# A change to a kernel

A Trainium2 kernel in raw Bass. Each change is traced through the code before it is run; then its result is given, and at the end why.

## The inputs

From the reference program:

~~~python
D_MODEL = 1024
BATCH = 1
SEQ = 512
DEPTH = 2
N_MIXERS = 2
ALPHA = (2 * DEPTH) ** 0.25
BETA = (8 * DEPTH) ** -0.25
LN_EPS = 1e-5
N_A = (DEPTH + 1) // 2
N_B = DEPTH // 2
D_FF = 2816
ML_HEADS = 4
ML_DQK = D_MODEL // (2 * ML_HEADS)
ML_DV = D_MODEL // ML_HEADS
ML_QK = ML_HEADS * ML_DQK
ML_PROJ = 2 * ML_QK + 2 * D_MODEL + 4 * ML_HEADS
CHUNK = 64
HEAD_DIM = 64
N_Q_HEADS = D_MODEL // HEAD_DIM
N_KV_HEADS = 4
GROUP = N_Q_HEADS // N_KV_HEADS
WINDOW = 128
BLOCK = 128
AT_PROJ = (N_Q_HEADS + 2 * N_KV_HEADS) * HEAD_DIM
MASK_VALUE = -1e30
HG_HEADS = 4
HG_DIM = 128
HG_WIDTH = HG_HEADS * HG_DIM
HG_CHUNK = 64
NSA_HEADS = 8
NSA_KV_HEADS = 2
NSA_GROUP = NSA_HEADS // NSA_KV_HEADS
NSA_DIM = 64
NSA_WIDTH = NSA_HEADS * NSA_DIM
NSA_KV_WIDTH = NSA_KV_HEADS * NSA_DIM
CMP_LEN = 32
CMP_STRIDE = 16
CMP_HIDDEN = 256
SLC_LEN = 64
SLC_TOP = 16
SLC_QBLOCK = 32
WINDOW_2 = 512
SWA_QBLOCK = 128
N_BRANCH = 3
MIX_WIDTH = HG_WIDTH + NSA_WIDTH
ROPE_THETA = 10000.0
def setup_inputs(seed=0):
    out = dict(first_inputs(seed))
    for name, value in second_inputs(seed + 1).items():
        if name != "x":
            out[name + "_2"] = value
    return out
def setup_inputs(seed=0):
    import zlib
    import numpy as np
    out = dict(_drawn_inputs(seed))
    spreads = {}
    factors = {'ml_norm_g': 8.0,
     'at_sink': 8.0,
     'hg_lb_logits_2': 8.0,
     'q_gain_2': 7.082,
     'k_gain_2': 7.718,
     'cmp_pe_k_2': 7.852}
    for name, (base, spread) in spreads.items():
        noise = np.random.default_rng([zlib.crc32(name.encode()), seed]).standard_normal(out[name].shape)
        drawn = base * np.exp(spread * noise) if base else spread * noise
        out[name] = __import__('jax').numpy.asarray(drawn.astype(out[name].dtype))
    for name, factor in factors.items():
        out[name] = (out[name] * factor).astype(out[name].dtype)
    return out
~~~

## The kernel

This version passes the check below. Parts that the changes do not touch are left out, as marked.

~~~python
from contextlib import ExitStack
import numpy as np
import concourse.bass as bass
from concourse import mybir
P = 128
T = 512
D = 1024
KD = D // P
FF = 2816
KF = FF // P
ALPHA = 4 ** 0.25
LN_EPS = 1e-5
RMS_EPS = 1e-6
NEG = -1e30
UT = 8
NRAW = 4
NW = 4
AHEAD = 2
LAST = 4
ALU = mybir.AluOpType
ACT = mybir.ActivationFunctionType
AX = mybir.AxisListType.X
# ... lines 23 to 25 left out
ADD, SUB, MULT, MAX, MIN = ALU.add, ALU.subtract, ALU.mult, ALU.max, ALU.min
EXP, SQUARE, SQRT, COPY, IDENT, SILU, SIGM, LN, ABS = (
    ACT.Exp, ACT.Square, ACT.Sqrt, ACT.Copy, ACT.Identity, ACT.Silu, ACT.Sigmoid, ACT.Ln, ACT.Abs)
V_EPS = 0
V_GB = 4
V_MNG = 8
V_SINK = 16
V_LB = 32
V_HGN = 48
V_QG, V_KG = 50, 52
V_NM = 60
V_N = 76
R_LNG, R_LNB, R_NM, R_NF = 0, 6, 12, 14
# ... lines 39 to 77 left out
def table_spans():
    at, spans = 0, {}
    for k, v in lay_tables().items():
        spans[k] = (at, v.shape[1])
        at += v.shape[1]
    return spans, at
SPANS, TABLE_N = table_spans()
class Tally:
    def __init__(self, make):
        self.make, self.sems, self.value, self.n = make, {}, {}, {}
        self.known = False
    def sem(self, name):
        if name not in self.sems:
            self.sems[name] = self.make("s_" + name)
        return self.sems[name]
    def up(self, name, *key, by=1):
        self.n[name] = self.n.get(name, 0) + by
        self.value[name, key] = self.n[name]
        return self.sem(name), by
    def also(self, name, *key):
        self.value[name, key] = self.n[name]
    def at(self, name, *key):
        return self.sem(name), self.value[name, key] if self.known else 1
class Nothing:
    def go(self, *a, **k):
        return self
# ... lines 104 to 106 left out
def f32(ap):
    return ap.bitcast(F32)
def over(ap, n):
    return ap[:, None, :].broadcast_to([ap.shape[0], n, ap.shape[1]])
def along(ap, n):
    return ap[:, :, None].broadcast_to([ap.shape[0], ap.shape[1], n])
def blocks(ap, f=P):
    return ap.rearrange("p (i f) -> p i f", f=f)
PLAN = [("ffn_ln", 0), ("mlstm", 1), ("ffn_ln", 2), ("ffn_ln", 3), ("window", 4), ("ffn_ln", 5, V_NM), ("nsa", 0, R_NF),
        ("ffn_rms", R_NM + 1), ("nsa", 1, R_NF + 1), ("ffn_end",)]
WIN_ORDER = [h for t in range(8) for h in ((t % 4) + 8 * (t // 4), (t % 4) + 4 + 8 * (t // 4))]
NSA_ORDER = [h for t in range(4) for h in (t, 4 + t)]
class Chip:
    def __init__(self, nc, ctx, xin, xtin, wst, vec, row, tab, mats_in, out):
        self.nc, self.xin, self.xtin, self.wst, self.vec, self.row, self.tab = nc, xin, xtin, wst, vec, row, tab
        self.mats_in, self.out = mats_in, out
        self.tally = Tally(lambda name: ctx.enter_context(nc.semaphore(name)))
        self.up, self.at, self.also = self.tally.up, self.tally.at, self.tally.also
        sb = self.sb = lambda name, shape, dt=F32, scope=ctx: scope.enter_context(nc.sbuf_tensor(name, shape, dt))
        self.ps = ctx.enter_context(nc.psum_tensor("ps", [P, 8, 512], F32))
        self.raw = [sb(f"raw{i}", [P, UT * P]) for i in range(NRAW)]
        self.whi = [sb(f"whi{i}", [P, UT * P], F32R) for i in range(NW)]
        self.wlo = [sb(f"wlo{i}", [P, UT * P], F32R) for i in range(NW)]
        self.xr = sb("xr", [P, 4, D])
        self.xh = sb("xh", [P, KD, T], F32R)
        self.xl = sb("xl", [P, KD, T], F32R)
# ... lines 133 to 141 left out
    def begin(self):
        self.tally.n = {}
        self.nhi = self.nlo = 0
    def bank(self, i):
        return self.ps[:, i, :]
    def col(self, c, n=1):
        return self.vc[:, c:c + n]
    def tabs(self, first, last=None):
        return self.tab[:, SPANS[first][0]:sum(SPANS[last or first])]
    def hi(self, a, upto):
        while self.nhi <= min(upto, self.n_units - 1):
            u = self.nhi
            a.wait_ge(*self.at(f"raw{u % NRAW}", u))
            if u >= NW:
                a.wait_ge(*self.at("gemm", "unit", u - NW))
            a.activation(self.whi[u % NW][:, :], self.raw[u % NRAW][:, :], COPY).then_inc(*self.up("whi", u))
            self.nhi += 1
    def lo(self, v, upto):
        while self.nlo <= min(upto, self.n_units - 1):
            u = self.nlo
            v.wait_ge(*self.at("whi", u))
            v.tensor_tensor(self.wlo[u % NW][:, :], self.raw[u % NRAW][:, :], f32(self.whi[u % NW][:, :]), SUB).then_inc(*self.up("wlo", u))
            self.nlo += 1
    def fetch(self, s, u):
        if u >= NRAW:
            s.wait_ge(*self.at("wlo", u - NRAW))
        s.dma_start(self.raw[u % NRAW][:, :], self.wst[u, :, :]).then_inc(*self.up(f"raw{u % NRAW}", u, by=16))
    def stored(self, h, i):
        return self.rows[:, i // 2, T * (i % 2):T * (i % 2) + T] if h else self.tmp[i]
    def w(self, u, j, n=1):
        return self.whi[u % NW][:, j * P:(j + n) * P], self.wlo[u % NW][:, j * P:(j + n) * P]
    def three(self, t, out, u, j, xh, xl, first, last):
        wh, wl = self.w(u, j)
        t.matmul(out, wh, xh, start=first, stop=False)
        t.matmul(out, wh, xl, start=False, stop=False)
        return t.matmul(out, wl, xh, start=False, stop=last)
    def project(self, t, u, b, ks):
        if 0 in ks:
            t.wait_ge(*self.at("wlo", u))
        for k in ks:
            ins = self.three(t, self.bank(b), u, k, self.xh[:, k, :], self.xl[:, k, :], k == 0, k == KD - 1)
            if k == KD - 1:
                ins.then_inc(*self.up("gemm", "unit", u))
class Start:
    def __init__(self, c):
        self.c, self.xt = c, c.xr[:, :, :].rearrange("p i (a t) -> p (i a) t", t=T)
    def sync(self, s):
# ... lines 189 to 197 left out
        c.fetch(s, 3)
        s.wait_ge(*c.at("xl", "first", KD - 1))
        s.dma_start(c.xr[:, :, :], c.xin.rearrange("(i p) d -> p i d", p=P)).then_inc(*c.up("xrin", by=16))
    def scalar(self, a):
        c = self.c
        for k in range(KD):
            if k % 4 == 0:
                a.wait_ge(*c.at(f"xin{k // 4}"))
            a.activation(c.xh[:, k, :], self.xt[:, k, :], COPY).then_inc(*c.up("xh", "first", k))
            if k == 1:
                c.hi(a, 1)
        a.wait_ge(*c.at("vcin"))
    def vector(self, v):
        c = self.c
        for k in range(KD):
            v.wait_ge(*c.at("xh", "first", k))
            v.tensor_tensor(c.xl[:, k, :], self.xt[:, k, :], f32(c.xh[:, k, :]), SUB).then_inc(*c.up("xl", "first", k))
            if k == 1:
                c.lo(v, 1)
        v.wait_ge(*c.at("vcin"))
    def tensor(self, t):
        t.wait_ge(*self.c.at("resin"))
    def gpsimd(self, g):
        g.wait_ge(*self.c.at("vcin"))
class Norm:
    def __init__(self, c, n, kind, by, first, row=None, then=None):
        self.c, self.n, self.kind, self.by, self.row, self.then = c, n, kind, by, row, then
        self.banks = (first, 4 - first)
    def start(self, u0, k):
        self.u0, self.k = u0, k
        self.end = u0 + k
        return self
    def bank(self, h, i):
        return self.c.bank(self.banks[h] + i)
    def turned(self, i, h):
        return self.c.bank(self.banks[0] + (2 * (i % 2) + h if self.kind else i))
    def source(self, i, h):
        z = self.c.xr[:, i, :] if not self.kind or self.kind == "ln" and self.then is None else self.c.z[i % 2]
        return z[:, 4 * P * h:4 * P * h + 4 * P]
    def y_of(self, i, h):
        return "nyp" if h and i < 3 else "ny", self.n, i, h
    def unit(self, h, k):
        return self.u0 + h * self.k // 2 + k // 2
    def rows_s(self, s, done):
        c, n = self.c, self.n
        if done:
            s.wait_ge(*c.at(*done))
        if n and self.kind:
            s.wait_ge(*c.at("xl", n, 3, 1))
        for j in range({"ln": 2, "rms": 1, None: 0}[self.kind]):
            r = self.row + 6 * j
            s.dma_start(c.rows[:, j, :], c.row[r:r + 1, :].broadcast_to([P, D])).then_inc(*c.up("rows", n, by=16))
    def tile_t(self, t, h, k, i, xh, xl):
        c = self.c
        u, sl = self.unit(h, k), slice(i * P, i * P + P)
# ... lines 253 to 256 left out
        ins = t.matmul(b, xl[:, k, sl], wh, start=False, stop=k == self.k - 1)
        if k == self.k - 1:
            ins.then_inc(*c.up("gemm", "out", self.n, h, i))
        elif k % 2 and i == 3:
            ins.then_inc(*c.up("gemm", "unit", u))
        if k % 2 and i == 3:
            c.also("gemm", "unit", u)
    def tensor(self, t, xh, xl, ready):
        c, K = self.c, self.k
        for h in range(2):
            whole = K if h == 0 else K - 2 * LAST
            for k in range(whole):
                if k % 2 == 0:
                    t.wait_ge(*c.at("wlo", self.unit(h, k)))
                if h == 0:
                    t.wait_ge(*c.at(*ready(k)))
                if not self.kind and (h, k) == (1, 12):
                    for i in range(4):
                        self.turn_t(t, i, 0)
                for i in range(4):
                    self.tile_t(t, h, k, i, xh, xl)
        for i in range(4):
            for k in range(K - 2 * LAST, K):
                if i == 0 and k % 2 == 0:
                    t.wait_ge(*c.at("wlo", self.unit(1, k)))
                if i >= 2 and k == K - LAST and self.kind:
                    for j in range(2):
                        self.turn_t(t, i - 2, j)
                if i >= 1 and k == K - LAST and not self.kind:
                    self.turn_t(t, i - 1, 1)
                self.tile_t(t, 1, k, i, xh, xl)
        if not self.kind:
            self.turn_t(t, 3, 1)
    def turn_t(self, t, i, h):
        c, n = self.c, self.n
        if i == h == 0:
            t.wait_ge(*c.at("res", n, 0, 3))
        if not self.kind:
            t.wait_ge(*c.at("res", n, h, i))
            if h:
                t.wait_ge(*c.at("copied", 0, i))
        elif self.kind == "ln" and self.then is None:
            t.wait_ge(*c.at(*self.y_of(i, h)))
        else:
            t.wait_ge(*c.at("nz", n, i, h))
        if self.kind and i >= 2 and h == 0:
            t.wait_ge(*c.at("xl", n + 1, i - 2, 1))
        b, x = self.turned(i, h), self.source(i, h)
        for k in range(4):
            ins = t.transpose(b[:, k * P:k * P + P], x[:, k * P:k * P + P], c.ident)
        ins.then_inc(*c.up("turn", n, i, h))
    def lead_t(self, t, u0, banks):
        c, n = self.c, self.n
        def part(m, i0, i1):
            sl = slice(i0 * P, i1 * P)
            if i0 == 0:
                t.wait_ge(*c.at("wlo", u0 + m))
            t.wait_ge(*c.at("xl", n + 1, i1 - 1, 1))
            for k in range(KD):
                ins = c.three(t, banks[m][:, sl], u0 + m, k, c.xh[:, k, sl], c.xl[:, k, sl], k == 0, k == KD - 1)
            if i1 == 4:
                ins.then_inc(*c.up("gemm", "unit", u0 + m))
        for m in range(2):
            part(m, 0, 2)
            for h in range(2):
                self.turn_t(t, 2 + m, h)
        for i in (2, 3):
            part(0, i, i + 1)
            part(1, i, i + 1)
    def add_v(self, v, h, i):
        c, n = self.c, self.n
        x, st = c.xr[:, i, 4 * P * h:4 * P * h + 4 * P], c.st[:, i, :]
        v.wait_ge(*c.at("gemm", "out", n, h, i))
        if n == 0 and h == i == 0:
            v.wait_ge(*c.at("xrin"))
        v.scalar_tensor_tensor(out=x, in0=self.bank(h, i), scalar=self.by, in1=x, op0=MULT, op1=ADD).then_inc(*c.up("res", n, h, i))
        if self.kind == "ln":
            v.wait_ge(*c.at("res", n, h, i))
            v.bn_stats(st[:, 6 * h:6 * h + 6], x).then_inc(*c.up("nbn", n, h, i))
            if h:
                v.wait_ge(*c.at("nbn", n, 1, i))
                v.bn_aggr(st[:, 12:14], st[:, 0:12].rearrange("p (a n) -> p a n", n=6)).then_inc(*c.up("nmv", n, i))
        elif self.kind == "rms" and h == 0:
            v.wait_ge(*c.at("nsq", n, 0, i))
            v.tensor_scalar(st[:, 1:2], st[:, 0:1], 1.0 / D, RMS_EPS, MULT, ADD).then_inc(*c.up("nmv", n, i))
    def scale_v(self, v, i):
        c, n = self.c, self.n
        x, st = c.xr[:, i, :], c.st[:, i, :]
        H = lambda ap, h: ap[:, 4 * P * h:4 * P * h + 4 * P]
# ... lines 346 to 372 left out
    def low_v(self, v, i):
        c, n = self.c, self.n
        sl = slice(i * P, i * P + P)
        for h in range(2):
            b = self.turned(i, h)
            v.wait_ge(*c.at("xh", n + 1, i, h))
            if self.then is None:
                ins = v.tensor_tensor(c.xl[:, 4 * h:4 * h + 4, sl], blocks(b), f32(c.xh[:, 4 * h:4 * h + 4, sl]), SUB)
            else:
                for k in range(4):
                    j = 4 * h + k
                    ins = v.scalar_tensor_tensor(out=c.xl[:, j, sl], in0=b[:, k * P:k * P + P], scalar=c.col(self.then + j),
                                                 in1=f32(c.xh[:, j, sl]), op0=MULT, op1=SUB)
            ins.then_inc(*c.up("xl", n + 1, i, h))
    def vector(self, v):
        c, K, u0 = self.c, self.k, self.u0
# ... lines 389 to 398 left out
                c.lo(v, self.end + 1)
            self.add_v(v, 1, i)
            if self.kind:
                self.scale_v(v, i)
                if i == 1:
                    self.low_v(v, 0)
                if i == 2:
                    c.lo(v, self.end)
                    self.low_v(v, 1)
        if self.kind:
            c.lo(v, self.end + 2)
            self.low_v(v, 2)
            self.low_v(v, 3)
    def square_a(self, a, h, i):
        c, n = self.c, self.n
        if self.kind != "rms":
            return
        x, st = c.xr[:, i, 4 * P * h:4 * P * h + 4 * P], c.st[:, i, :]
        a.wait_ge(*c.at("res", n, h, i))
        if (h, i) != (0, 0):
            a.wait_ge(*c.at("nsq", n, h - (i == 0), (i - 1) % 4))
        a.activation(c.tmp[4], x, SQUARE, accum_out=st[:, 2 * h:2 * h + 1]).then_inc(*c.up("nsq", n, h, i))
    def root_a(self, a, i):
        c, n = self.c, self.n
        x, st = c.xr[:, i, :], c.st[:, i, :]
# ... lines 424 to 441 left out
    def high_a(self, a, i):
        c, n = self.c, self.n
        sl = slice(i * P, i * P + P)
        for h in range(2):
            b = self.turned(i, h)
            a.wait_ge(*c.at("turn", n, i, h))
            if self.then is None:
                ins = a.activation(c.xh[:, 4 * h:4 * h + 4, sl], blocks(b), COPY)
            else:
                for k in range(4):
                    j = 4 * h + k
                    ins = a.activation(c.xh[:, j, sl], b[:, k * P:k * P + P], COPY, scale=c.col(self.then + j))
            ins.then_inc(*c.up("xh", n + 1, i, h))
    def copy_a(self, a, h, i):
        c = self.c
        a.wait_ge(*c.at("turn", self.n, i, h))
        a.activation(c.stored(h, i), self.turned(i, h), COPY).then_inc(*c.up("copied", h, i))
    def scalar(self, a):
        c, K, u0 = self.c, self.k, self.u0
# ... lines 461 to 474 left out
                if self.kind:
                    self.high_a(a, 1)
                c.hi(a, self.end + 1)
            if self.kind:
                self.root_a(a, i)
                if i == 1:
                    self.high_a(a, 0)
            else:
                self.copy_a(a, 1, i)
        if self.kind:
            c.hi(a, self.end + 2)
            self.high_a(a, 2)
            self.high_a(a, 3)
    def pool_end(self):
        return ("nyp", self.n, 2, 1) if self.kind == "ln" else ("turn", self.n, 3, 1)
    def gpsimd(self, g):
        c, n = self.c, self.n
        if self.kind != "ln":
            return
        for i in range(3):
            x, st = c.xr[:, i, 4 * P:8 * P], c.st[:, i, :]
            if i == 0:
                g.wait_ge(*c.at("rows", n))
            g.wait_ge(*c.at("nrc", n, i))
            g.wait_ge(*c.at("ncg", n, i, 1))
            g.tensor_scalar(x, x, st[:, 15:16], 1.0, MULT, MULT).then_inc(*c.up("nyp", n, i, "scaled"))
            g.wait_ge(*c.at("nyp", n, i, "scaled"))
            g.tensor_tensor(x, x, c.rows[:, 1, 4 * P:8 * P], ADD).then_inc(*c.up("nyp", n, i, 1))
class Ffn:
    units = 2 * KF + KF
    def __init__(self, c, s, u0, before, nm, hh, hl):
        self.c, self.s, self.u0, self.before, self.hh, self.hl = c, s, u0, before, hh, hl
        self.nm = nm.start(u0 + 2 * KF, KF)
    def bank(self, j, i):
        return self.c.bank((2 * j + i) % 4 + (self.before.banks[1] if self.before and j < 2 else 0))
    def tensor(self, t):
        c, s, u0 = self.c, self.s, self.u0
        for j in range(KF):
            u = u0 + 2 * j
            if j == 0 and self.before:
                self.before.lead_t(t, u, (self.bank(0, 0), self.bank(0, 1)))
                continue
            for k in range(KD):
                if j == 0:
                    t.wait_ge(*c.at("xl", "first", k))
                for i in range(2):
                    if k == 0:
                        t.wait_ge(*c.at("wlo", u + i))
                        if j >= 2:
                            t.wait_ge(*(c.at("gated", s, j - 2) if i else c.at("silu", s, j - 2)))
                    ins = c.three(t, self.bank(j, i), u + i, k, c.xh[:, k, :], c.xl[:, k, :], k == 0, k == KD - 1)
                    if k == KD - 1:
                        ins.then_inc(*c.up("gemm", "unit", u + i))
        self.nm.tensor(t, self.hh, self.hl, lambda k: ("hl", s, k))
    def scalar(self, a):
        c, s, u0 = self.c, self.s, self.u0
        for j in range(KF):
            u = u0 + 2 * j
            c.hi(a, u + 1 + AHEAD)
            a.wait_ge(*c.at("gemm", "unit", u))
            if j >= 2:
                a.wait_ge(*c.at("gated", s, j - 2))
            a.activation(c.tmp[j % 2], self.bank(j, 0), SILU).then_inc(*c.up("silu", s, j))
            a.wait_ge(*c.at("gated", s, j))
            a.activation(self.hh[:, j, :], c.tmp[2 + j % 2], COPY).then_inc(*c.up("hh", s, j))
        self.nm.scalar(a)
    def vector(self, v):
        c, s, u0 = self.c, self.s, self.u0
        for j in range(KF):
# ... lines 544 to 546 left out
            v.wait_ge(*c.at("silu", s, j))
            v.wait_ge(*c.at("gemm", "unit", u + 1))
            if j >= 2:
                v.wait_ge(*c.at("hh", s, j - 2))
# ... lines 551 to 554 left out
    def gpsimd(self, g):
        self.nm.gpsimd(g)
class OutProj:
    units = KD
    def __init__(self, c, u0, ver, nm):
        self.c, self.u0, self.ver = c, u0, ver
        self.nm = nm.start(u0, KD)
    def tensor(self, t):
        c = self.c
        for k in range(KD):
            t.wait_ge(*c.at("xl", self.ver, k))
        self.nm.tensor(t, c.xh, c.xl, lambda k: ("xl", self.ver, k))
    def scalar(self, a):
        self.nm.scalar(a)
    def vector(self, v):
        self.nm.vector(v)
    def gpsimd(self, g):
        self.nm.gpsimd(g)
class Mlstm:
# ... lines 574 to 576 left out
        self.c, self.u0, self.before = c, u0, before
        def sb(name, shape):
            return c.sb("m" + name, shape, F32, scope)
# ... lines 580 to 585 left out
        self.att = sb("at", [P, 4 * 64])
# ... lines 587 to 600 left out
        def put(slot, chunk, *steps):
            chunk += 4 * slot
            place.setdefault(chunk, []).extend(steps)
# ... lines 604 to 625 left out
                put(s + 2, 2, ("mean", n // 2))
                put(s + 3, 1, ("var", n // 2))
        out = []
        for p in range(25):
            for q in range(4):
                out.append(("mm", p, q))
                out += place.pop(4 * p + q, [])
            out.append(("evac", p))
            if p >= 17:
                out.append(("gate", p - 17))
        return out + [x for k in sorted(place) for x in place[k]] + [("store", i) for i in range(8)]
    @staticmethod
    def keys(n, i):
        s = i if n % 2 == 0 else 3 - i
        return s, ((s * P, T) if n % 2 == 0 else (0, (s + 1) * P)), (((s + 1) * P, T) if n % 2 == 0 else (0, s * P))
    def tensor(self, t):
        c = self.c
        up, at = c.up, c.at
        for kind, *a in self.steps:
            if (kind, *a) in self.freed and self.freed[(kind, *a)]:
                t.wait_ge(*at(*self.freed[(kind, *a)]))
            if kind == "mm":
                p, q = a
                if p == q == 0:
                    self.before.lead_t(t, self.u0, (c.bank(0), c.bank(1)))
                if p < 2:
                    continue
                if q == 0:
                    t.wait_ge(*at("mev", p - 2))
                c.project(t, self.u0 + p, p % 2, range(2 * q, 2 * q + 2))
            elif kind == "vt":
                h, x = a
                t.wait_ge(*at("mev", 4 * h + 3 + x))
                for i in range(4):
                    ins = t.transpose(c.bank(7)[:, i * P:(i + 1) * P], self.vx[x][:, i * P:(i + 1) * P], c.ident)
                ins.then_inc(*up("mturn", h, x))
            elif kind == "at":
                t.wait_ge(*at("mrows"))
                for i in range(4):
                    ins = t.transpose(c.bank(7)[:, i * 64:(i + 1) * 64], self.fx[:, i * P:(i + 1) * P], c.ident[0:64, 0:64])
                ins.then_inc(*up("mturn", "at"))
            elif kind in ("bA", "bB"):
# ... lines 668 to 702 left out
                t.wait_ge(*at("msq", h, 1))
                t.matmul(c.bank(7), self.mean256, c.tmp[3], start=True, stop=False)
                t.matmul(c.bank(7), self.mean256, c.tmp[4], start=False, stop=True).then_inc(*up("mvar", h))
    def scalar(self, a_):
        c, a = self.c, a_
        up, at = c.up, c.at
        g, f, e1, e2 = c.tmp[0:4]
        for kind, *x in self.steps:
            if kind == "mm" and x[1] == 0:
                c.hi(a, self.u0 + x[0] + AHEAD)
            elif kind == "evac":
                p, = x
                b, name = c.bank(p % 2), self.names[p]
                h = (p - 1) // 4
                a.wait_ge(*at("gemm", "unit", self.u0 + p))
                if name == "g":
                    a.activation(g, b, IDENT, bias=c.col(V_GB)).then_inc(*up("mev", p))
                elif name[0] in "qk":
                    if h >= 2:
                        a.wait_ge(*at("mpv", 2 * (h - 2) + 1, 3))
                    dst = (self.q if name[0] == "q" else self.k)[h % 2]
                    a.activation(dst[:, :], b, COPY, scale=1.0 if name[0] == "q" else P ** -0.5).then_inc(*up("mev", p))
                elif name[0] in "vw":
                    i = "vw".index(name[0])
                    if h >= 1:
# ... lines 728 to 789 left out
    def fin_t(self, i):
        return self.c.tmp[i]
    def vector(self, v):
        c = self.c
        up, at = c.up, c.at
        g, f, e1, e2 = c.tmp[0:4]
        for kind, *x in self.steps:
# ... lines 797 to 834 left out
            elif kind == "qk":
# ... lines 836 to 839 left out
                if (n, i) >= (0, 2):
                    v.wait_ge(*at("mpv", *divmod(4 * n + i - 2, 4)))
                v.tensor_tensor(self.pt[i % 2][:, lo:hi], c.bank(2 + i % 2)[:, lo:hi], self.wt[i % 2][:, lo:hi], MULT).then_inc(*up("mp", n, i))
            elif kind == "fin":
                n, = x
# ... lines 845 to 872 left out
            elif kind == "store":
# ... lines 874 to 881 left out
                v.wait_ge(*at("xh", "m", i))
                v.tensor_tensor(c.xl[:, i, :], self.hs[:, i, :], f32(c.xh[:, i, :]), SUB).then_inc(*up("xl", "m", i))
    def gpsimd(self, g):
        c = self.c
        up, at = c.up, c.at
# ... lines 887 to 898 left out
    def tables(self, s, after):
        c = self.c
        s.wait_ge(*c.at(*after))
        s.dma_start(self.tb[:, :], c.tabs("mle", "mean256")).then_inc(*c.up("mtb", by=16))
class Window:
    units = 12 + KD
    blocks = [(t, i) for t in range(8) for i in range(4)]
    def __init__(self, c, u0, before, scope):
        self.c, self.u0, self.before = c, u0, before
        def sb(name, shape):
            return c.sb("w" + name, shape, F32, scope)
        self.q, self.k, self.vt = sb("q", [P, 8, T]), sb("k", [P, 2, T]), sb("v", [P, 4, 2 * P])
        self.dist, self.nsink = sb("d", [P, 3 * P]), sb("ns", [P, 16])
        self.sx = [sb(f"s{i}", [P, 2, 3 * P]) for i in range(2)]
        self.pp = [sb(f"p{i}", [P, 2, 3 * P]) for i in range(4)]
        self.pt = [sb(f"t{i}", [P, 2, 3 * P]) for i in range(2)]
        self.small = [sb(f"m{i}", [P, 16]) for i in range(3)]
    @staticmethod
    def near(i):
        return max(0, i - 1), min(3, i + 1)
    def tensor(self, t):
        c = self.c
        up, at = c.up, c.at
        self.before.lead_t(t, self.u0, (c.bank(0), c.bank(1)))
        for p in range(2, 12):
            if p >= 4:
                t.wait_ge(*at("wev", p - 4))
            c.project(t, self.u0 + p, p % 4, range(KD))
            if p in (4, 5):
                t.wait_ge(*at("wev", p - 2))
                for i in range(4):
                    ins = t.transpose(c.bank(p)[:, i * P:(i + 1) * P], c.tmp[p % 2][:, i * P:(i + 1) * P], c.ident)
                ins.then_inc(*up("wturn", "v", p - 4))
        for p in range(8, 12):
            t.wait_ge(*at("wev", p))
        t.wait_ge(*at("wvt", 1))
        n_units = len(self.blocks)
        for m in range(-1, n_units + 4):
            if m + 1 < n_units:
                n = m + 1
                x, i = self.blocks[n]
                j0, j1 = self.near(i)
                if n >= 2:
                    t.wait_ge(*at("wbias", n - 2))
                for g in range(2):
                    d = slice(64 * g, 64 * g + 64)
                    ins = t.matmul(c.bank(2 * (n % 2) + g)[:, 0:(j1 - j0 + 1) * P], self.q[d, x, i * P:(i + 1) * P],
                                   self.k[d, x // 4, j0 * P:(j1 + 1) * P], start=True, stop=True)
                ins.then_inc(*up("wqk", n))
            if 0 <= m - 4:
                n = m - 4
                x, i = self.blocks[n]
                j0, j1 = self.near(i)
                b = c.bank(6 + x % 2)
                t.wait_ge(*at("wpt", n))
                if i == 0 and x >= 2:
                    t.wait_ge(*at("xl", "w", x - 2))
                for g in range(2):
                    for j in range(j0, j1 + 1):
                        v0 = (x // 4) * P + 64 * g
                        ins = t.matmul(b[64 * g:64 * g + 64, i * P:(i + 1) * P], self.vt[:, j, v0:v0 + 64],
                                       self.pt[n % 2][:, g, (j - j0) * P:(j - j0 + 1) * P], start=j == j0, stop=j == j1)
                ins.then_inc(*up("wpv", n))
            if 0 <= m - 3 < n_units:
                n = m - 3
                j0, j1 = self.near(self.blocks[n][1])
                t.wait_ge(*at("wscale", n))
                if n:
                    t.wait_ge(*at("wpt", n - 1))
                for g in range(2):
                    for j in range(j1 - j0 + 1):
                        ins = t.transpose(c.bank(4 + g)[:, j * P:(j + 1) * P], self.pp[n % 4][:, g, j * P:(j + 1) * P], c.ident)
                ins.then_inc(*up("wturn", n))
    def scalar(self, a):
        c = self.c
        up, at = c.up, c.at
        for p in range(12):
            c.hi(a, self.u0 + p + AHEAD)
            a.wait_ge(*at("gemm", "unit", self.u0 + p))
            b = c.bank(p % 4)
            if p < 2:
                a.activation(self.k[:, p, :], b, COPY).then_inc(*up("wev", p))
            elif p < 4:
                a.activation(c.tmp[p % 2], b, COPY).then_inc(*up("wev", p))
            else:
                a.activation(self.q[:, p - 4, :], b, COPY, scale=0.125).then_inc(*up("wev", p))
        n_units = len(self.blocks)
        c.hi(a, self.u0 + 12 + AHEAD)
# ... lines 987 to 1013 left out
    def vector(self, v):
        c = self.c
        up, at = c.up, c.at
# ... lines 1017 to 1026 left out
        for m in range(n_units + 4):
# ... lines 1028 to 1055 left out
            if 0 <= m - 4:
                n = m - 4
                x, i = self.blocks[n]
                if i == 3:
                    v.wait_ge(*at("xh", "w", x))
                    v.tensor_tensor(c.xl[:, x, :], c.bank(6 + x % 2), f32(c.xh[:, x, :]), SUB).then_inc(*up("xl", "w", x))
    def gpsimd(self, g):
        c = self.c
        up, at = c.up, c.at
        for n, (x, i) in enumerate(self.blocks):
            j0, j1 = self.near(i)
            w, p, sm = (j1 - j0 + 1) * P, self.pp[n % 4], self.small[n % 3]
            g.wait_ge(*at("winv", n))
            for k in range(2):
                ins = g.tensor_scalar(p[:, k, 0:w], p[:, k, 0:w], sm[:, 2 + k:3 + k], 1.0, MULT, MULT)
            ins.then_inc(*up("wscale", n))
    def tables(self, s, after):
        c = self.c
        s.wait_ge(*c.at(*after))
        s.dma_start(self.dist[:, :], c.tabs("dist")).then_inc(*c.up("wtb", by=16))
def rings(steps, use):
    count, before, out = {}, {}, {}
    for kind, *a in steps:
        if kind in use:
            ring, release = use[kind]
            n = count[ring] = count.get(ring, -1) + 1
            b = ring[n % len(ring)]
            out[(kind, *a)] = b, before.get((ring, b))
            before[ring, b] = release(*a)
    return out
class Nsa:
    slots = ("hq0 hf0 hi0 hg0 ck cv k0 v0 hq1 hf1 hi1 hg1 k1 v1 gt hq2 hf2 hi2 hg2 q0 q1 hq3 hf3 hi3 hg3 H0 q2 q3 H1").split()
# ... lines 1088 to 1091 left out
        self.c, self.l, self.u0, self.before, self.after = c, l, u0, before, after
        early = ExitStack()
        def sb(name, shape, dt=F32, scope=scope):
            return c.sb(f"{name}{l}", shape, dt, scope)
        def ring(name, n, shape, scope=early):
            return [c.sb(f"{name}{l}{i}", shape, F32, scope) for i in range(n)]
# ... lines 1098 to 1118 left out
        self.unit, u = {}, u0
# ... lines 1120 to 1124 left out
        self.banks = rings(self.steps, {
            "lp": ((2, 3), lambda h, m: (*x("lk"), h, m)),
            "bp": ((2, 3), lambda h, i: (*x("bk"), h, i)),
            "turn": ((4,), lambda name: (*x("tok"), name)),
            "h1": ((4,), lambda ch: (*x("hid"), ch)),
            "h2": ((4,), lambda ch: (*x("hn"), "kc", "gain") if ch == 0 else (*x("vcp"),)),
# ... lines 1131 to 1146 left out
        place, at = {}, {name: i for i, name in enumerate(self.slots)}
        def put(slot, chunk, *steps):
            place.setdefault(4 * slot + chunk, []).extend(steps)
# ... lines 1150 to 1192 left out
    def tables(self, s, after):
        c, l = self.c, self.l
        s.wait_ge(*c.at(*after))
        s.dma_start(self.htb[:, :], c.tabs("lv16", "keep")).then_inc(*c.up("nhtb", l, by=16))
        s.dma_start(self.tb[:, :], c.tabs("le", "sin")).then_inc(*c.up("ntb", l, by=16))
        s.dma_start(self.mats[:, :, :], c.mats_in[l].rearrange("c p n -> p c n")).then_inc(*c.up("nmats", l, by=16))
    def half(self, m):
        return self.levels[m]
    def x_of(self, h, m, second=0):
        return self.hx[(self.of[h, m][0] + second) % 3]
    def x_before(self, e, h, m):
        n = self.of[h, m][0]
        for j in range(n, n + (2 if self.levels[m] == "b" else 1)):
            if j >= 3:
                e.wait_ge(*self.c.at("nqe", self.l, *self.taken[j - 3]))
                e.wait_ge(*self.c.at("nke", self.l, *self.taken[j - 3]))
    def e_of(self, h, m):
        order = [x for x in self.of if x[1] != 7]
        i = order.index((h, m))
        return i % 2, order[i - 2] if i >= 2 else None
    def tensor(self, t):
        c, l = self.c, self.l
        up, at = c.up, c.at
        seen = set()
        for step in self.steps:
            kind, *a = step
            if step in self.banks:
                b, before = self.banks[step]
                b = c.bank(b)
                if before:
                    t.wait_ge(*at(*before))
            table = {"hn2": "ntb", "vm": "nhtb", "h2": "nmats"}.get(kind)
            if table and table not in seen:
                seen.add(table)
                t.wait_ge(*at(table, l))
            if kind == "mm":
                p, q = a
                name = self.slots[p]
                u = self.unit[name]
                if p == q == 0:
                    self.before.lead_t(t, u, (c.bank(0), c.bank(1)))
                if p < 2:
                    continue
                if q == 0:
                    t.wait_ge(*at("nev", l, p - 2))
                if name[0] != "H":
                    c.project(t, u, p % 2, range(2 * q, 2 * q + 2))
                    continue
                if q == 0:
                    t.wait_ge(*at("nxx", l, int(name[1])))
                t.wait_ge(*at("wlo", u + q))
                o = c.bank(p % 2)[0:62, 0:2 * P]
                for k in range(4 * q, 4 * q + 4):
                    wh, wl = c.w(u + q, 2 * (k % 4), 2)
                    t.matmul(o, self.xxh[:, k, :], wh, start=k == 0, stop=False)
                    t.matmul(o, self.xxh[:, k, :], wl, start=False, stop=False)
                    ins = t.matmul(o, self.xxl[:, k, :], wh, start=False, stop=k == 15)
                ins.then_inc(*up("gemm", "unit", u + q))
            elif kind == "turn":
                name, = a
                t.wait_ge(*at("nev", l, self.slots.index(name)))
                for i in range(4):
                    if name == "gt":
# ... lines 1256 to 1278 left out
            elif kind == "bp":
                h, i = a
                j, _ = self.e_of(h, 8)
                K = lambda i: self.ke[j][:, i * P:(i + 1) * P]
                Q = lambda i: self.qe[j][:, i * P:(i + 1) * P]
# ... lines 1284 to 1288 left out
            elif kind == "val":
                h, = a
                t.wait_ge(*at("nlk", l, h, 7))
                t.wait_ge(*at("nbk", l, h, 1))
                t.wait_ge(*at("ntok", l, f"hi{h}"))
                off = {0: (0, 384), 1: (384, 640), 2: (640, 768)}
                for j in range(4):
# ... lines 1296 to 1314 left out
            elif kind == "h1":
                ch, = a
                t.wait_ge(*at("nev", l, self.slots.index(f"H{ch}")))
                for i in range(2):
                    ins = t.transpose(b[:, 64 * i:64 * i + 62], self.cc[0:62, ch, i * P:(i + 1) * P], c.ident[0:62, 0:62])
# ... lines 1320 to 1332 left out
    def scalar(self, a):
        c, l = self.c, self.l
        up, at = c.up, c.at
        a.wait_ge(*at("nlb", l, "d"))
        a.activation(self.lbs[:, 4:12], self.lbs[:, 4:12], EXP).then_inc(*up("nlbx", l))
        for step in self.steps:
            kind, *x = step
            if kind == "mm":
                p, q = x
                name = self.slots[p]
                if name[0] == "H":
                    c.hi(a, self.unit[name] + q + AHEAD)
                elif q == 0:
                    c.hi(a, self.unit[name] + AHEAD)
            elif kind == "evac":
                p, = x
                name, b = self.slots[p], c.bank(p % 2)
                a.wait_ge(*at("gemm", "unit", self.unit[name] + (3 if name[0] == "H" else 0)))
                if name[0] == "h":
                    h = int(name[2])
                    if name[1] in "qf" and h >= 2:
                        a.wait_ge(*at("nval", l, h - 2))
                    if name[1] == "q":
                        ins = a.activation(self.hq[h % 2][:, :], b, SILU)
                    elif name[1] == "f":
                        ins = a.activation(self.hb[h % 2][:, :], b, SIGM)
                    elif name[1] == "g":
                        ins = a.activation(self.hres[:, h, :], b, SILU)
                    else:
# ... lines 1362 to 1373 left out
                else:
# ... lines 1375 to 1378 left out
                    ins = a.activation(self.copy_of(name), b, COPY)
                ins.then_inc(*up("nev", l, p))
            elif kind == "fl":
                h, = x
# ... lines 1383 to 1419 left out
            elif kind == "hn1":
# ... lines 1421 to 1428 left out
                else:
                    a.wait_ge(*at("nev", l, self.slots.index(name)))
                    src = self.copy_of(name)
                a.activation(c.tmp[2][:, 0:n], src, SQUARE).then_inc(*up("hsq", l, name))
# ... lines 1433 to 1456 left out
    def tmp0_before(self, e, name):
        order = ["hi0", "v0", "hi1", "v1", "gt", "hi2", "hi3"]
        if order.index(name):
            e.wait_ge(*self.c.at("nturn", self.l, order[order.index(name) - 1]))
    def copy_of(self, name):
        return self.c.tmp[1] if name in ("k0", "q0", "q2") else self.t6
    def hn_before(self, name):
        order = [s[1] for s in self.steps if s[0] == "hn1"]
        i = order.index(name)
        return order[i - 1] if i else None
    def vector(self, v):
        c, l = self.c, self.l
        up, at = c.up, c.at
# ... lines 1470 to 1496 left out
        for step in self.steps:
# ... lines 1498 to 1505 left out
            elif kind == "evac" and self.slots[x[0]][:2] == "hf":
                p, = x
                h = int(self.slots[p][2])
                b = self.hb[h % 2][:, :]
                v.wait_ge(*at("nev", l, p))
                v.tensor_scalar(b, b, cs[7][:, h:h + 1], cs[6][:, h:h + 1], MULT, ADD).then_inc(*up("nhf", l, h, "f"))
                v.wait_ge(*at("nhf", l, h, "f"))
# ... lines 1513 to 1529 left out
            elif kind == "lm" and self.half(x[1]):
# ... lines 1531 to 1535 left out
                if m == 0:
                    v.wait_ge(*at("nev", l, self.slots.index(f"hq{h}")))
                v.tensor_tensor(self.qe[i][:, :], self.hq[h % 2][:, :], self.x_of(h, m), MULT).then_inc(*up("nqe", l, h, m))
            elif kind == "lk":
# ... lines 1540 to 1568 left out
            elif kind == "vm":
# ... lines 1570 to 1574 left out
                v.wait_ge(*at("nho", l, h, "num"))
                v.wait_ge(*at("nev", l, self.slots.index(f"hg{h}")))
                v.scalar_tensor_tensor(out=self.hres[:, h, :], in0=c.tmp[4], scalar=c.col(V_HGN + l), in1=self.hres[:, h, :],
                                       op0=MULT, op1=MULT).then_inc(*up("nho", l, h))
# ... lines 1579 to 1622 left out
            elif kind == "cmp":
                ch, = x
                v.wait_ge(*at("nev", l, self.slots.index("ckcv"[2 * ch:2 * ch + 2])))
                if ch:
                    v.wait_ge(*at("nev", l, self.slots.index("H0")))
                    v.wait_ge(*at("nxx", l, 0))
                for g in range(2):
# ... lines 1630 to 1642 left out
            elif kind == "store":
                h, = x
                v.wait_ge(*at("xh", f"n{l}", h))
                v.tensor_tensor(c.xl[:, h, :], self.hres[:, h, :], f32(c.xh[:, h, :]), SUB).then_inc(*up("xl", f"n{l}", h))
        self.attend_v(v)
    def gpsimd(self, g):
        c, l = self.c, self.l
        up, at = c.up, c.at
# ... lines 1651 to 1683 left out
    def attend_t(self, t):
        c, l = self.c, self.l
        up, at = c.up, c.at
# ... lines 1687 to 1697 left out
        for m in range(n_units + 3):
# ... lines 1699 to 1717 left out
            if 0 <= m - 3:
# ... lines 1719 to 1724 left out
                if i == 0 and g == 0 and x >= 2:
                    t.wait_ge(*at("xl", f"n{l}", 4 + x - 2))
                t.wait_ge(*at("apt0", l, n))
                t.wait_ge(*at("apt1", l, n))
# ... lines 1729 to 1745 left out
    def attend_a(self, a):
        c, l = self.c, self.l
        up, at = c.up, c.at
        nmx, sm = self.st1[:, 8:40], self.st1[:, 40:72]
        a.wait_ge(*at("xl", f"n{l}", 3))
        a.wait_ge(*at("ntok", l, "vc"))
        c.hi(a, self.u0 + 35 + AHEAD)
# ... lines 1753 to 1786 left out
    def attend_v(self, v):
        c, l = self.c, self.l
        up, at = c.up, c.at
# ... lines 1790 to 1805 left out
        for hf in range(2):
# ... lines 1807 to 1816 left out
            v.wait_ge(*at("ac", l, hf, "gate"))
            v.tensor_tensor(p3, p3, along(s, 31), MULT).then_inc(*up("ac", l, hf, "part"))
            v.wait_ge(*at("ac", l, hf, "part"))
            for u in range(4):
# ... lines 1821 to 1847 left out
                    v.tensor_tensor(c.xl[:, 4 + x, :], c.bank(6 + x % 2), f32(c.xh[:, 4 + x, :]), SUB).then_inc(*up("xl", f"n{l}", 4 + x))
# ... lines 1849 to 1855 left out
    def attend_g(self, g):
        c, l = self.c, self.l
        up, at = c.up, c.at
        for n, (x, _, i) in enumerate(self.pairs):
            w, p, s = (i + 1) * P, self.pp[n % 4], self.small[n % 3]
            g.wait_ge(*at("ainv", l, n))
            for br in range(2):
                ins = g.tensor_scalar(p[:, br, 0:w], p[:, br, 0:w], s[:, 2 + br:3 + br], 1.0, MULT, MULT)
            ins.then_inc(*up("ascale", l, n))
# ... lines 1865 to 1870 left out
        u, n, ffns, nm, rows, tables, after = 0, 0, 0, None, {}, {}, None
# ... lines 1872 to 1902 left out
        def tensor_program(t):
            start.tensor(t)
            for stage in stages:
                stage.tensor(t)
        def scalar_program(a):
            c.nhi = 0
            start.scalar(a)
            for stage in stages:
                stage.scalar(a)
        def vector_program(v):
            c.nlo = 0
            start.vector(v)
            for stage in stages:
                stage.vector(v)
        def gpsimd_program(g):
            start.gpsimd(g)
            for stage in stages:
                stage.gpsimd(g)
# ... lines 1921 to 1935 left out
        nothing = Nothing()
# ... lines 1937 to 1942 left out
        def _(e):
            sync_program(e)
        @block.tensor
        def _(e):
            tensor_program(e)
        @block.vector
        def _(e):
            vector_program(e)
        @block.scalar
        def _(e):
            scalar_program(e)
        @block.gpsimd
        def _(e):
            gpsimd_program(e)
def columns(w, cols=None):
    w = np.asarray(w)
    if cols is None:
        cols = np.arange(w.shape[1])
    cols = np.asarray(cols)
    picked = w[:, np.maximum(cols, 0)]
    if (cols < 0).any():
        picked[:, cols < 0] = 0
    k, n = picked.shape
    return picked.reshape(k // P, P, n // P, P).transpose(2, 0, 1, 3).reshape(-1, P, P)
def rows_of(w):
    w = np.asarray(w)
    k = w.shape[0] // P
    return w.reshape(k, P, 2, 4, P).transpose(2, 0, 3, 1, 4).reshape(-1, P, P)
def head_pairs(order, dim=64):
    return np.concatenate([np.arange(h * dim, (h + 1) * dim) for h in order])
def stream(inp, plan):
    parts = []
    def ffn(w_in, w_out):
        w = columns(w_in).reshape(2, KF, KD, P, P)
        parts.append(w.transpose(1, 0, 2, 3, 4).reshape(-1, P, P))
        parts.append(rows_of(w_out))
# ... lines 1979 to 1982 left out
        elif step[0] in ("ffn_rms", "ffn_end"):
# ... lines 1984 to 2018 left out
def vectors(inp):
    v = np.zeros((P, V_N), np.float32)
    def put(at, a):
        a = np.asarray(a).reshape(-1, P)
        v[:, at:at + a.shape[0]] = a.T
    v[:, V_EPS] = LN_EPS / ALPHA ** 2
    v[:, V_EPS + 1] = RMS_EPS
    for q, at in enumerate((0, 64, 32, 96)):
# ... lines 2027 to 2029 left out
    for l in range(2):
        put(V_LB + 4 * l, inp["hg_lb_logits_2"][l])
        v[:, V_HGN + l] = inp["hg_gnorm_2"][l]
        v[:, V_QG + l] = np.tile(inp["q_gain_2"][l], 2)
        for b in range(3):
            v[:, V_KG + 4 * l + b] = np.tile(inp["k_gain_2"][l, b], 2)
    put(V_NM, inp["norm_mix_2"])
    return v
def small_mats(inp):
    m = np.zeros((2, 2, P, 32 + 128), np.float32)
    for l in range(2):
        for i, n in enumerate("kv"):
            m[l, i, :, :32] = np.tile(inp[f"cmp_pe_{n}_2"][l].T, (2, 1))
            m[l, i, :, 32:] = inp[f"cmp_w2_{n}_2"][l].reshape(2, P, 64).transpose(1, 0, 2).reshape(P, 128)
    return m
def arrange(inp, plan, x):
    t = lay_tables()
    x = np.asarray(x).reshape(T, D)
    return {
        "in_x": np.ascontiguousarray(x),
        "in_xt": np.ascontiguousarray(x.T),
        "in_w": stream(inp, plan),
        "in_vec": vectors(inp),
        "in_row": np.concatenate([np.asarray(inp[k], np.float32).reshape(-1, D) for k in ("ln_g", "ln_b", "norm_mix_2", "norm_ffn_2")]),
        "in_tab": np.concatenate([t[k] for k in SPANS], axis=1),
        "in_mat": small_mats(inp),
    }
def kernel(**inputs):
# ... lines 2058 to 2064 left out
    args = [nc.dram_tensor(k, a.shape, _mybir.dt.float32, kind="ExternalInput").ap() for k, a in arrays.items()]
    args.append(nc.dram_tensor("out_0", [D, T], _mybir.dt.float32, kind="ExternalOutput").ap())
# ... lines 2067 to 2070 left out
~~~

## The check

Each version is built for the chip and then run in the instruction-level simulator with its race detector on. The run must end, and the outputs must be finite and agree with the reference within bounds. A version can fail by a data race, a semaphore race, a deadlock, NaN or inf, wrong values, a read of memory that it has not written, or a refusal by the build. The simulator fills memory that was never written with NaN and refuses most reads of bytes that still belong to an earlier tile.

## Change 1, to the kernel above

~~~diff
--- before.py
+++ after.py
@@ -307,22 +307,19 @@
         ins.then_inc(*c.up("turn", n, i, h))
     def lead_t(self, t, u0, banks):
         c, n = self.c, self.n
-        def part(m, i0, i1):
-            sl = slice(i0 * P, i1 * P)
-            if i0 == 0:
-                t.wait_ge(*c.at("wlo", u0 + m))
-            t.wait_ge(*c.at("xl", n + 1, i1 - 1, 1))
-            for k in range(KD):
-                ins = c.three(t, banks[m][:, sl], u0 + m, k, c.xh[:, k, sl], c.xl[:, k, sl], k == 0, k == KD - 1)
-            if i1 == 4:
-                ins.then_inc(*c.up("gemm", "unit", u0 + m))
-        for m in range(2):
-            part(m, 0, 2)
-            for h in range(2):
-                self.turn_t(t, 2 + m, h)
-        for i in (2, 3):
-            part(0, i, i + 1)
-            part(1, i, i + 1)
+        for i in range(2):
+            sl = slice(2 * i * P, 2 * i * P + 2 * P)
+            t.wait_ge(*c.at("xl", n + 1, 2 * i + 1, 1))
+            for m in range(4):
+                if i == 0:
+                    t.wait_ge(*c.at("wlo", u0 + m))
+                for k in range(KD):
+                    ins = c.three(t, banks[m][:, sl], u0 + m, k, c.xh[:, k, sl], c.xl[:, k, sl], k == 0, k == KD - 1)
+                if i:
+                    ins.then_inc(*c.up("gemm", "unit", u0 + m))
+                elif m < 2:
+                    for h in range(2):
+                        self.turn_t(t, 2 + m, h)
     def add_v(self, v, h, i):
         c, n = self.c, self.n
         x, st = c.xr[:, i, 4 * P * h:4 * P * h + 4 * P], c.st[:, i, :]
@@ -408,6 +405,7 @@
         if self.kind:
             c.lo(v, self.end + 2)
             self.low_v(v, 2)
+            c.lo(v, self.end + 3)
             self.low_v(v, 3)
     def square_a(self, a, h, i):
         c, n = self.c, self.n
@@ -484,6 +482,7 @@
         if self.kind:
             c.hi(a, self.end + 2)
             self.high_a(a, 2)
+            c.hi(a, self.end + 3)
             self.high_a(a, 3)
     def pool_end(self):
         return ("nyp", self.n, 2, 1) if self.kind == "ln" else ("turn", self.n, 3, 1)
@@ -511,8 +510,9 @@
         c, s, u0 = self.c, self.s, self.u0
         for j in range(KF):
             u = u0 + 2 * j
-            if j == 0 and self.before:
-                self.before.lead_t(t, u, (self.bank(0, 0), self.bank(0, 1)))
+            if j < 2 and self.before:
+                if j == 0:
+                    self.before.lead_t(t, u, [self.bank(m // 2, m % 2) for m in range(4)])
                 continue
             for k in range(KD):
                 if j == 0:
@@ -635,6 +635,9 @@
                 out.append(("gate", p - 17))
         return out + [x for k in sorted(place) for x in place[k]] + [("store", i) for i in range(8)]
     @staticmethod
+    def bank(p):
+        return p if p < 4 else p % 2
+    @staticmethod
     def keys(n, i):
         s = i if n % 2 == 0 else 3 - i
         return s, ((s * P, T) if n % 2 == 0 else (0, (s + 1) * P)), (((s + 1) * P, T) if n % 2 == 0 else (0, s * P))
@@ -647,12 +650,12 @@
             if kind == "mm":
                 p, q = a
                 if p == q == 0:
-                    self.before.lead_t(t, self.u0, (c.bank(0), c.bank(1)))
-                if p < 2:
+                    self.before.lead_t(t, self.u0, [c.bank(m) for m in range(4)])
+                if p < 4:
                     continue
                 if q == 0:
                     t.wait_ge(*at("mev", p - 2))
-                c.project(t, self.u0 + p, p % 2, range(2 * q, 2 * q + 2))
+                c.project(t, self.u0 + p, self.bank(p), range(2 * q, 2 * q + 2))
             elif kind == "vt":
                 h, x = a
                 t.wait_ge(*at("mev", 4 * h + 3 + x))
@@ -712,7 +715,7 @@
                 c.hi(a, self.u0 + x[0] + AHEAD)
             elif kind == "evac":
                 p, = x
-                b, name = c.bank(p % 2), self.names[p]
+                b, name = c.bank(self.bank(p)), self.names[p]
                 h = (p - 1) // 4
                 a.wait_ge(*at("gemm", "unit", self.u0 + p))
                 if name == "g":
@@ -919,10 +922,9 @@
     def tensor(self, t):
         c = self.c
         up, at = c.up, c.at
-        self.before.lead_t(t, self.u0, (c.bank(0), c.bank(1)))
-        for p in range(2, 12):
-            if p >= 4:
-                t.wait_ge(*at("wev", p - 4))
+        self.before.lead_t(t, self.u0, [c.bank(m) for m in range(4)])
+        for p in range(4, 12):
+            t.wait_ge(*at("wev", p - 4))
             c.project(t, self.u0 + p, p % 4, range(KD))
             if p in (4, 5):
                 t.wait_ge(*at("wev", p - 2))
@@ -1221,6 +1223,8 @@
                 b = c.bank(b)
                 if before:
                     t.wait_ge(*at(*before))
+                elif kind in ("lp", "bp"):
+                    t.wait_ge(*at("nev", l, 3))
             table = {"hn2": "ntb", "vm": "nhtb", "h2": "nmats"}.get(kind)
             if table and table not in seen:
                 seen.add(table)
@@ -1230,8 +1234,8 @@
                 name = self.slots[p]
                 u = self.unit[name]
                 if p == q == 0:
-                    self.before.lead_t(t, u, (c.bank(0), c.bank(1)))
-                if p < 2:
+                    self.before.lead_t(t, u, [c.bank(m) for m in range(4)])
+                if p < 4:
                     continue
                 if q == 0:
                     t.wait_ge(*at("nev", l, p - 2))
@@ -1346,7 +1350,7 @@
                     c.hi(a, self.unit[name] + AHEAD)
             elif kind == "evac":
                 p, = x
-                name, b = self.slots[p], c.bank(p % 2)
+                name, b = self.slots[p], c.bank(p if p < 4 else p % 2)
                 a.wait_ge(*at("gemm", "unit", self.unit[name] + (3 if name[0] == "H" else 0)))
                 if name[0] == "h":
                     h = int(name[2])
~~~

### Trace

**Step 1. The hunks.**
- `lead_t`: four units `u0..u0+3` into four banks, in two token halves of 256 columns; waits on `xl`, `wlo`; raises `gemm`; transposes of tiles 2, 3 after `m` 0, 1.
- `Norm.vector`: adds `c.lo(v, self.end + 3)` between `low_v(2)` and `low_v(3)`.
- `Norm.scalar`: adds `c.hi(a, self.end + 3)` between `high_a(2)` and `high_a(3)`.
- `Ffn.tensor`: `j` 0 and 1 both go to `lead_t`, with four banks.
- `Mlstm`: new `bank(p)`; skips `p < 4`; projection and evacuation use it.
- `Window.tensor`: lead into banks 0..3; loop from `p = 4`.
- `Nsa.tensor`: `nev 3` wait before the first `lp`/`bp`; lead into banks 0..3; skips `p < 4`.
- `Nsa.scalar`: evacuation reads bank `p` for `p < 4`.

**Step 2. The new tensor order.** Let E = `u0` = the Norm's `end`.
- `i = 0`: wait `xl(n+1,1,1)`; `wlo E`, unit E columns 0:256, turns (2,0), (2,1); `wlo E+1`, turns (3,0), (3,1); `wlo E+2`; `wlo E+3`.
- `i = 1`: wait `xl(n+1,3,1)`; four units on columns 256:512, each raising `gemm unit`.

**Step 3. Do `hi`/`lo` of E+3 close a cycle?** `hi` waits `gemm unit u - NW`, which is E-1. That is the Norm's last unit, counted in `tile_t` at `k % 2 and i == 3`, before the lead. `fetch` of E+3 waits `wlo E-1`, which the tensor engine awaited inside `Norm.tensor`.
- Scalar: `hi(E+2)`, `high_a(2)` (needs turns 2, issued after `wlo E`), `hi(E+3)`, `high_a(3)` (needs turns 3, issued after `wlo E+1`).
- Vector: `lo(E+2)`, `low_v(2)`, `lo(E+3)`, `low_v(3)`.
- `wlo E` and `wlo E+1` are awaited before the same turns as in the old code. Turns 3 wait `xl(n+1,1,1)`, raised at `i == 2`.
- The tensor wait on `wlo E+3` comes after all four turns, and `lo(E+3)` needs only `low_v(2)` and `whi E+3`.

No cycle forms among these three engines. The position of `fetch(E+3)` among the table and row waits lies in `sync_program`, which is left out.

**Step 4. Weight slots.** `NW = 4`, so E..E+3 occupy four distinct slots and stay live through both halves. Slot E is rewritten by `hi(E+4)`, which waits `gemm unit E`, now raised in half `i = 1`. The first such call:
- `Ffn.scalar`, `j = 1`: `u + 1 + AHEAD` = E+5.
- Mlstm, Window, Nsa, `p = 2`: E+4.

Each comes after `high_a(3)` in the scalar stream, so half 1 never depends on them. At `j = 0`, `hi(E+3)` finds the unit already counted and does nothing.

**Step 5. Accumulation bits.** Half 0 completes all eight `k` in a bank before half 1 issues `start=True` into it. The Trainium skill, "PSUM — Partial Sum Buffer", states that a first matmul clears bits over the bank but not data, so the finished columns 0:256 survive. Only one group is open per bank at a time.

**Step 6. Are the two extra banks free when the lead writes them?** The Norm has `banks = (first, 4 - first)`; with `kind` set, the transposes use `banks[0] + 0..3`.
- Ffn: `bank(m // 2, m % 2)` gives `m + before.banks[1]`, so the lead uses the other four banks; the two extra ones are those `j = 1` used before.
- Mlstm, Window, Nsa pass banks 0..3. The old lead used banks 0, 1 while tiles 2, 3 were turned into `banks[0]..+3`; with `first = 0` these would overlap, so `first = 4` there (set in left-out lines) and banks 0..3 are `banks[1]`.

The last readers of `banks[1] + i` are `add_v(v, 1, i)`, raising `res(n,1,i)`.
- Bank +2 is written at `m = 2`, after `turn_t(2, h)`, which waits `y_of(2,h)` or `nz(n,2,h)`. For `h = 1` with plain ln this is `nyp`, which follows `nrc` and `ncg` of tile 2.
- Bank +3 is written after `turn_t(3, h)`, which waits `ny` or `nz` of tile 3.

Those are outputs of normalising tile `i`, which reads `xr[:, i, :]` after `add_v(1, i)`. The lines that raise `ny` and `nz` are in `scale_v`, left out.

**Step 7. Does half 0 read what others write?** It reads `xh`, `xl` columns 0:256 under `xl(n+1,1,1)`, which is counted after tile 0's. `high_a(2)`, `low_v(2)` write columns 256:384 and read banks in `banks[0]`: disjoint bytes and banks. Half 1 waits `xl(n+1,3,1)`, counted after tile 2's on the same vector semaphore.

**Step 8. Ffn continuation.** At `j = 2` the banks are 0, 1 without offset; waits `silu 0`, `gated 0`. With `banks[1] = 4`, banks 0..3 held the turns; the wait on `xl(n+1,3,1)` covers their last readers. With `banks[1] = 0`, `j = 2` and `j = 3` overwrite lead banks under `silu j-2` and `gated j-2`. `gemm unit` is still raised in order E..E+3. No waits are lost for `j = 1`: `wlo` moved into the lead, and `j >= 2` never applied.

**Step 9. Window.** `p = 4..7` write banks 0..3 after `wev p-4`. The scalar side already read `c.bank(p % 4)`, and this matches the lead. Transposes at `p = 4, 5` wait `wev 2, 3` unchanged.

**Step 10. Nsa.** Slot 4 writes bank 0, last read by evacuation 0; it waits `nev 2`. The value is a running count on one semaphore raised by scalar in slot order, so it includes evacuation 0. Slot 5 writes bank 1 after `nev 3`. Units are consecutive for slots 0..3, none of which is an `H` slot. Banks 2, 3 form the `lp`/`bp` ring; the first use of each bank has no `before` and now waits `nev 3`.

Can that wait hang? If an `lp` were placed before `("evac", 3)`, scalar reaches evacuation 3 only through its earlier steps. The projection for slot 3 is already finished in the lead, so it would block only if a scalar step before evacuation 3 waited on that `lp` or on tensor work behind it, directly or through another engine. The printed consumer `lk` is on vector. `order` is left out.

**Step 11. Mlstm.** `p = 4` waits `mev 2`, and `p = 5` waits `mev 3`, covering banks 0, 1 as in step 10. Banks 2, 3 are also the score banks: `c.bank(2 + i % 2)` in `qk`. No wait is added. Does the first score matmul overwrite them early? From `h = (p - 1) // 4` and `4 * h + 3 + x`, the slots are g = 0, q and k of head 0 at 1 and 2, v = 3, w = 4. Head 0's scores need both q and k evacuated, so `mev 2`, which frees bank 2. Bank 3 needs `mev 3`. The tensor engine waits for it at `("mm", 5, 0)` and at `("vt", 0, 0)`. Whether `qk (0,1)` is placed after one of these is decided in left-out lines 604 to 625 and 668 to 702. The printed vector step also multiplies by `wt`, which concerns the reader only.

Evacuation 2 reads bank 2 after `gemm unit E+2`, while the tensor engine writes bank 3 or 0: different banks.

**Step 12. Weighing.** The printed lines give no cycle, no slot overwrite and no interleaved groups; no space is added. Riskiest new access: evacuation 3 in Mlstm reading bank 3 ahead of the score matmul there, closed by `t.wait_ge(*at("mev", p - 2))` at `p = 5` for every step after it. Next is the lead's write to `banks[1] + 3`, closed by the tile-3 wait in `turn_t`. The remaining exposure is a race or hang from unseen placement. The forecast is a pass.

Verdict before the run: it passes the check (chance of passing: 66 in 100).

### Result

The version passed the check. It also gave the right result on a Trainium2 chip.

## Why change 1 passed

A near version failed with a data race:

~~~text
PsumBankConflict: PSUM bank conflict (core 0): Activation READ(ps) and the earlier PE WRITE(ps) both use PSUM bank 3, partitions 0-31, and nothing orders them: the earlier instruction is PE instruction #9075 and engine Activation is only synchronized with PE instructions through #9064.
Prior Instruction I-11249 :  PE Matmult out=[dt.float32@ps_set+1952:[[4096, 32], [1, 32]]] in=[dt.float32@hqe01_set+416:[[512, 128], [1, 32]], dt.float32@hke01_set+384:[[512, 128], [1, 32]]] start_tensor_calc=True stop_tensor_calc=True tile_size=(128, 32) tile_position=(0, 0) 
[cut]
~~~

From that version to this one:

~~~diff
--- before.py
+++ after.py
@@ -1224,4 +1224,6 @@
                 if before:
                     t.wait_ge(*at(*before))
+                elif kind in ("lp", "bp"):
+                    t.wait_ge(*at("nev", l, 3))
             table = {"hn2": "ntb", "vm": "nhtb", "h2": "nmats"}.get(kind)
             if table and table not in seen:
~~~

The weakest place is PSUM banks 2 and 3 in `Nsa`. The lead now projects slots 2 and 3 into them, and scalar evacuates them through `c.bank(p if p < 4 else p % 2)`. The same banks form the `lp`/`bp` ring, whose first use of each bank has no `before`. In the old kernel the projections stayed in banks `p % 2`, so no evacuation read banks 2 or 3 and no wait was needed.

The guard is `elif kind in ("lp", "bp"): t.wait_ge(*at("nev", l, 3))`. `nev` is a running count raised by scalar in slot order, so it covers evacuations 2 and 3.

Without it, the message names a PE matmul on `hqe01`/`hke01`, I-11249, writing bank 3 (offset 1952 = 3·512 + 416), partitions 0-31, and an unordered Activation read of that bank, likely evacuation 3 (`hg0`); the printed part does not name it.

The rule comes from the Trainium skill, "PSUM — Partial Sum Buffer": two engines on one bank and quadrant must be ordered by a semaphore, even on different columns; collisions give an error and wrong data. The message agrees. No chip run of the near version is shown; the overwrite could also spoil the projection before it is read.

The trace in hindsight. The forecast was right. Step 10 decided it: it saw that the ring's first use of banks 2 and 3 lacks a `before` and that `nev 3` closes it. One detail of step 11 is false: the projection into bank 0 at `p = 4` cannot run while evacuation 2 reads bank 2, because it first waits `mev 2`; the conclusion that no bank is shared still holds. Step 12 ranked Mlstm's bank 3 as riskiest, while the near run shows the Nsa ring needed the added line. Steps 3, 6, 10 and 11 rested on left-out lines (`sync_program`, `first = 4` inferred, `scale_v`/`root_a`, the order of the Nsa steps, the placement of `qk (0,1)`). The pass settles them for this run: no hang from `fetch(E+3)` or `nev 3`, and no race reported on Mlstm's bank 3 or the lead's banks.

To carry over. When a change moves early projections into PSUM banks that a later ring also uses, check the first use of each ring bank: it has no predecessor to wait on, so it needs its own wait on the evacuation of that bank unless an earlier wait of the tensor engine already covers it.
